# Hybrid layer stack: retention, neighbourhood, state-space and sparse attention with feed-forwards

A Trainium2 kernel in raw Bass, and a series of changes to it. Each change is traced through the code, then its result is given.

The kernel carries a 256 by 1024 activation through three mixing blocks (retention with neighbourhood attention, a state-space scan, and gated attention branches), with feed-forward layers between them. The sync queue streams weight slots into a ring of `raw` buffers, and each slot is split into a high and a low part so that `three` can sum three matmuls per product. Most intermediate tensors are column ranges of one SBUF tensor, `arena`, cut out by `view`; ranges of different stages overlap on purpose. Matmul results go through the eight banks of `PS` and are evacuated by the scalar and vector engines. Ordering is by hand-counted semaphores: `done` records a count, `at` waits for it, and `build` runs twice so that the second pass knows every count.

## The inputs

The reference program's inputs, by name, type and shape:

~~~text
x: float32 [1, 256, 1024]
norm_mix_pre: float32 [2, 1024]
norm_mix_post: float32 [2, 1024]
norm_ffn_pre: float32 [2, 1024]
norm_ffn_post: float32 [2, 1024]
ab_w_in: float32 [1, 1024, 3584]
ab_ret_decay_logit: float32 [1, 2, 8]
ab_ret_gn_g: float32 [1, 512]
ab_na_rpb: float32 [1, 8, 15, 31]
ab_w_out: float32 [1, 1024, 1024]
c_w_in: float32 [1, 1024, 5184]
c_conv_w: float32 [1, 5, 3072]
c_conv_b: float32 [1, 3072]
c_dt_bias: float32 [1, 2, 32]
c_a_log: float32 [1, 2, 32]
c_d_skip: float32 [1, 32]
c_norm_g: float32 [1, 2048]
c_w_out: float32 [1, 2048, 1024]
ffn_w_up: float32 [2, 1024, 5632]
ffn_conv_w: float32 [2, 3, 5632]
ffn_conv_b: float32 [2, 5632]
ffn_w_down: float32 [2, 2816, 1024]
norm_w_2: float32 [1, 1024]
w_in_2: float32 [1, 1024, 5912]
q_norm_a_2: float32 [1, 64]
k_norm_a_2: float32 [1, 64]
q_norm_b_2: float32 [1, 64]
k_norm_cmp_2: float32 [1, 64]
k_norm_sel_2: float32 [1, 64]
k_norm_win_2: float32 [1, 64]
cmp_pos_k_2: float32 [1, 32, 64]
cmp_w1_k_2: float32 [1, 2048, 256]
cmp_w2_k_2: float32 [1, 256, 64]
cmp_pos_v_2: float32 [1, 32, 64]
cmp_w1_v_2: float32 [1, 2048, 256]
cmp_w2_v_2: float32 [1, 256, 64]
rel_bias_2: float32 [32, 16]
w_branch_a_2: float32 [1, 512, 1024]
w_branch_b_2: float32 [1, 512, 1024]
w_out_2: float32 [1, 1024, 1024]
~~~

## The kernel

This version passes the check below. Parts that the changes do not touch are left out, as marked.

~~~python
from contextlib import ExitStack
import numpy as np
import concourse.bass as bass
from concourse import mybir
ALU = mybir.AluOpType
ACT = mybir.ActivationFunctionType
F32 = mybir.dt.float32
F32R = mybir.dt.float32r
AXX = mybir.AxisListType.X
P = 128
S = 256
NT = S // P
D = 1024
KD = D // P
EPS = 1e-6
NEG = -1e30
DH = 64
NH = 8
FF = 2816
FI = FF // 256
SI = 2048
SG = 4
SHG = 8
XBC = SI + 2 * SG * P
CL, CS, NCMP = 32, 16, 15
GW = 64
NRAW, NHI, NLO = 4, 3, 3
SLOT = 2048
class Counts:
    def __init__(self, nc, ctx, known):
        self.nc, self.ctx, self.known = nc, ctx, known
        self.sems, self.count, self.marks = {}, {}, {}
    def sem(self, family):
        if family not in self.sems:
            self.sems[family] = self.ctx.enter_context(self.nc.semaphore(family))
            self.count[family] = 0
        return self.sems[family]
    def done(self, family, key=0, by=1):
        s = self.sem(family)
        self.count[family] += by
        assert (family, key) not in self.marks or by == 16, (family, key)
        self.marks[(family, key)] = self.count[family]
        return s, by
    def at(self, family, key=0):
        s = self.sem(family)
        if self.known is None:
            return s, max(1, self.marks.get((family, key), 1))
        return s, self.known[(family, key)]
def bc(ap, axis, n):
    a = ap.unsqueeze(axis)
    shape = list(a.shape)
    shape[axis] = n
    return a.to_broadcast(shape)
def shape_constants():
# ... lines 55 to 84 left out
    n_ = np.maximum(dd, 0)
    nf = np.maximum(n_, 16).astype(np.float32)
    large = 16 + (np.log(nf / np.float32(16)) / np.float32(np.log(64.0)) * np.float32(16)).astype(np.int32)
    bucket = np.where(n_ < 16, n_, np.minimum(large, 31))
    onehot = ((np.arange(32)[:, None] == bucket[None, :]) & (dd[None, :] >= 0)).astype(np.float32)
    negs = np.tile(np.where(dd >= 0, 0.0, NEG)[None, :], (16, 1)).astype(np.float32)
    return at, table, pfb, onehot, negs
CONST_AT, CONST_TABLE, CONST_PFB, CONST_ONEHOT, CONST_NEGS = shape_constants()
NCONST = CONST_TABLE.shape[1]
def vector_rows(I):
    r = lambda ap: ap.rearrange("(k p) -> k p", p=P)
    rows = []
    for l in range(2):
# ... lines 98 to 107 left out
    for l in range(2):
        for k in range(3):
            rows.append((f"fw{l}{k}", r(I["ffn_conv_w"][l, k])))
        rows.append((f"fb{l}", r(I["ffn_conv_b"][l])))
    return rows
def build(nc, I, out, known):
    ctx = ExitStack()
    with ctx:
        C = Counts(nc, ctx, known)
        done, at = C.done, C.at
        def sb(name, shape, dt=F32):
            return ctx.enter_context(nc.sbuf_tensor(name, shape, dt))
        PS = ctx.enter_context(nc.psum_tensor("PS", [P, 8, 512], F32))
# ... lines 121 to 132 left out
        col_at, n = {}, 0
        for name, ap in rows:
            k = ap.shape[0]
            if n % P + k > P:
                n += P - n % P
            col_at[name] = n
            n += k
        NR = -(-(n + 1) // P)
# ... lines 141 to 144 left out
        A = sb("arena", [P, 15000])
        def cc(name):
            a, b = CONST_AT[name]
            return cst[:, a:b]
        ident = cc("ident")
        def col(name, j=0):
            c = col_at[name] + j
            return cols[:, c:c + 1]
        slots, slot_no = [], {}
        def add(name, parts, width):
            slot_no[name] = len(slots)
            slots.append((parts, width))
        def wide(name, w, k0, c0, nk, nc_):
            add(name, [((nk, nc_, 0, nc_), w[k0 * P:(k0 + nk) * P, c0:c0 + nc_])], nk * nc_)
        def tm(name, w, c0, k0=0):
            for hf in range(2):
                wide((name, hf), w, k0 + 4 * hf, c0, 4, 512)
        def fm(name, w, c0, k0=0, j=0):
            wide((name, j), w, k0, c0, 8, 256)
        def dn(name, w, n, k0=0):
            for j in range(n):
                wide((name, j), w, k0 + 2 * j, 0, 2, 1024)
        def ffn_slots(l):
            up, down = I["ffn_w_up"][l], I["ffn_w_down"][l]
            for i in range(FI + 1):
                if i < FI:
                    wide(("G", l, i), up, 0, 256 * i, 8, 256)
                    wide(("V", l, i), up, 0, FF + 256 * i, 8, 256)
                if i >= 1:
                    wide(("D", l, i - 1), down, 2 * (i - 1), 0, 2, 1024)
# ... lines 175 to 186 left out
        cwin = I["c_w_in"][0]
        wide(("dt", 0), cwin, 0, SI + XBC, 8, 64)
        for g in range(SG):
            tm(("z", g), cwin, 512 * g)
# ... lines 191 to 198 left out
        KV = 2560
# ... lines 200 to 214 left out
        GM = KV + 792 + 512
        for n in range(2):
            tm(("GA", n), w2, GM + 512 * n)
            tm(("GB", n), w2, GM + D + 512 * n)
            wide((("YA", n), 0), I["w_branch_a_2"][0], 0, 512 * n, 4, 512)
            wide((("YB", n), 0), I["w_branch_b_2"][0], 0, 512 * n, 4, 512)
        dn("fo", I["w_out_2"][0], 4)
        NS = len(slots)
        def view(a, *shape):
            n = int(np.prod(shape))
            v = A[:, a:a + n]
            if len(shape) == 2:
                v = v.rearrange("p (a b) -> p a b", a=shape[0])
            elif len(shape) == 3:
                v = v.rearrange("p (a b c) -> p a b c", a=shape[0], b=shape[1])
            return v
        rqk = [view(1024 * i, NT, 512) for i in range(2)]
        nabias = view(0, NH, 6 * GW)
        rv, rg, nv = (view(3072 + 1024 * i, NT, 512) for i in range(3))
        rqT, rkT, nqT, nkT = (view(6144 + 1024 * i, 4, S) for i in range(4))
        pfb = view(10240, 2, 512)
        dcy = [view(11264 + 512 * i, 512) for i in range(2)]
        msc = [view(12288 + 512 * i, 512) for i in range(2)]
        spxs = {"ret": view(13400, 8, 16), "ssd": view(8448, 8, 128)}
        lg = A[:, 14500:14516]
        brow = A[:, 14516:14532]
        zt = [view(1024 * i, NT, 512) for i in range(2)]
        xs = [view(2048 + 1024 * i, NT, 512) for i in range(2)]
        bct = [view(4096 + 512 * i, 2, S) for i in range(2)]
        btm = view(5120, NT, P)
        vfb = view(5376, 2, NT, 512)
        vt = view(7424, 2, 512)
        am = [view(8448 + 512 * i, 4, P) for i in range(2)]
        ee = [view(9472 + 512 * i, 4, P) for i in range(2)]
        cvb = view(10496, 6, S)
        qk = view(12032, 2, NT, P)
        stt = view(12544, 2, 512)
        dtt = view(13568, 12, 64)
        ssx = view(14336, 0 or 1, 512)
        qaT, kaT, qbT = (view(1024 * i, 4, S) for i in range(3))
        va, za, zb = (view(3072 + 1024 * i, NT, 512) for i in range(3))
        kswT = view(6144, 4, S)
        vsw = view(7168, NT, 2, P)
        tb = view(7680, NH, S)
        sqb = view(9728, NT, 512)
        XC = [view(10752 + 512 * i, 16, 32) for i in range(2)]
        sc = [view(10752 + 512 * i, NT, S) for i in range(2)]
        pt = [view(11776 + 512 * i, 4, P) for i in range(2)]
        hid = view(12800, 2, 2, 32)
        hidr = view(12928, 2, P)
        vbd = view(13184, 8, DH)
        kcm = view(13696, 2, P)
        kcT = view(13952, 32)
        w2c = view(13984, 2, 2, DH)
        gb = view(14240, NT, 24)
        cpr = view(14300, NT, P)
        cpt = view(14560, NT, P)
        sg = [view(1024 * i, NT, 512) for i in range(2)]
        fac = [view(1024 * i, 4, S) for i in range(2)]
        fpr = [view(2048 + 512 * i, 2, S) for i in range(2)]
        rowb = view(0, NR + 1, P)
        oneh = A[0:32, 1024:1408]
        negs = A[0:16, 1408:1792]
        relb = A[0:32, 1792:1808]
        t5r = A[0:16, 13600:13984]
        chain = {}
        def link(eng, name, ins):
            chain[name] = chain.get(name, 0) + 1
            ins.then_inc(*done(name + "_chain", chain[name]))
            eng.wait_ge(*at(name + "_chain", chain[name]))
        def read(key):
            by_scalar = known is None or ("read_a", key) in known
            return at("read_a" if by_scalar else "read_v", key)
        toe = nc.dram_tensor("t5_rows", [16, P, 384], F32, kind="Internal").ap()
        narep = nc.dram_tensor("na_rows", [NH, GW, 465], F32, kind="Internal").ap()
        block = ctx.enter_context(nc.Block())
        @block.sync
        def _(sp):
            sp.dma_start(x[:, :, :], I["x"][0].rearrange("(t p) d -> p t d", p=P)).then_inc(*done("load_x", 0, 16))
            for n, (parts, width) in enumerate(slots):
                if n >= NRAW:
                    sp.wait_ge(*at("w_lo", n - NRAW))
                for (nk, nc_, a, b), src in parts:
                    dst = raw[n % NRAW][:, 0:nk * nc_].rearrange("p (k c) -> p k c", k=nk)[:, :, a:b]
                    sp.dma_start(dst, src.rearrange("(k p) c -> p k c", p=P))\
                        .then_inc(*done(f"w_raw{n % NRAW}", n, 16))
# ... lines 301 to 304 left out
        def _(pool):
            for n, (parts, width) in enumerate(slots):
                pool.wait_ge(*at("w_hi", n))
                if n >= NLO:
                    pool.wait_ge(*at("w_used", n - NLO))
                nc.gpsimd.tensor_tensor(wlo[n % NLO][:, 0:width], raw[n % NRAW][:, 0:width],
                                        whi[n % NHI][:, 0:width].bitcast(F32), ALU.subtract)\
                    .then_inc(*done("w_lo", n))
        @block.tensor
        def _(pe):
            mm = nc.tensor.matmul
            def three(o, wh, wl, ah, al, first, last, moving_w):
                if moving_w:
                    mm(o, ah, wh, start=first, stop=False)
                    mm(o, ah, wl, start=False, stop=False)
                    return mm(o, al, wh, start=False, stop=last)
                mm(o, wh, ah, start=first, stop=False)
                mm(o, wh, al, start=False, stop=False)
                return mm(o, wl, ah, start=False, stop=last)
            def slot_tm(name, b0, kt0, first, last, ncol=512, nk=4):
                n = slot_no[name]
# ... lines 326 to 333 left out
            def block_tm(name, b0):
                slot_tm((name, 0), b0, 0, True, False)
                slot_tm((name, 1), b0, 4, False, True)
            def slot_fm(name, b):
                n = slot_no[name]
                pe.wait_ge(*at("w_lo", n))
                h, l = whi[n % NHI], wlo[n % NLO]
                for m in range(2):
                    for k in range(KD):
                        c = k * 256 + m * P
                        i = three(PS[:, b, m * S:(m + 1) * S], h[:, c:c + P], l[:, c:c + P], Th[:, k, :], Tl[:, k, :],
                                  k == 0, k == KD - 1, False)
                i.then_inc(*done("w_used", n))
            def slot_dn(name, ah, al, first, last):
# ... lines 348 to 357 left out
            def tr(o, src, idn):
                return nc.tensor.transpose(o, src, idn)
            def to_T(name, src, nk, b0):
                for k in range(nk):
                    for t in range(NT):
                        i = tr(PS[:, b0 + k // 2, (k % 2) * S + t * P:(k % 2) * S + (t + 1) * P],
                               src[:, t, k * P:(k + 1) * P], ident)
                    i.then_inc(*done("turned", (name, k)))
            def norm_T(l):
                pe.wait_ge(*at("n_hn", (l, NT - 1)))
                to_T(("n", l), hn, KD, 0)
                pe.wait_ge(*at("T_lo", (("n", l), KD - 1)))
            def out_proj(name, n, kt_of):
                for j in range(n):
                    slot_dn((name, j), lambda k, t: Th[:, kt_of(2 * j + k), t * P:(t + 1) * P],
                            lambda k, t: Tl[:, kt_of(2 * j + k), t * P:(t + 1) * P], j == 0, j == n - 1)
# ... lines 374 to 390 left out
            pe.wait_ge(*at("load_t5"))
            mm(PS[0:16, 2, 0:384], relb, oneh, start=True, stop=True).then_inc(*done("set_up"))
            pe.wait_ge(*at("t5_sum"))
            pe.wait_ge(*at("cols"))
# ... lines 395 to 407 left out
            def ret_scores(h):
                b, k = (h % 2) * DH, h // 2
                if h >= 2:
                    pe.wait_ge(*at("r_m", h - 2))
                for s in range(NT):
                    i = mm(PS[:, 4 + h % 2, s * S:(s + 1) * S], rkT[b:b + DH, k, s * P:(s + 1) * P],
                           rqT[b:b + DH, k, :], start=True, stop=True)
                i.then_inc(*done("r_s", h))
            def ret_out(h):
                pe.wait_ge(*at("r_m", h))
                if h == 0:
                    pe.wait_ge(*read(("rv", 1)))
                for t in range(NT):
                    for s in range(NT):
                        i = mm(PS[:, 6 + t, h * DH:(h + 1) * DH],
                               msc[h % 2][:, s * S + t * P:s * S + (t + 1) * P],
                               rv[:, s, h * DH:(h + 1) * DH], start=s == 0, stop=s == NT - 1)
                i.then_inc(*done("r_pv", h))
# ... lines 426 to 439 left out
                def scores(i):
                    q, k, _, causal = heads[i]
                    if i >= 2:
                        pe.wait_ge(*at("a_sc", (tag, i - 2)))
                    for t in range(NT):
                        nk = P if causal and t == 0 else S
                        n = mm(PS[:, 4 + i % 2, t * S:t * S + nk], q(t), k(nk), start=True, stop=True)
                    n.then_inc(*done("a_s", (tag, i)))
                def turn(i):
                    causal = heads[i][3]
                    pe.wait_ge(*at("a_exp", (tag, i)))
                    if i >= 1:
                        pe.wait_ge(*at("a_pt", (tag, i - 1)))
                    for t in range(NT):
                        for c in range(1 if causal and t == 0 else 2):
                            n = tr(PS[:, 6, (2 * t + c) * P:(2 * t + c + 1) * P], sc[i % 2][:, t, c * P:(c + 1) * P], ident)
                    n.then_inc(*done("a_t", (tag, i)))
# ... lines 457 to 477 left out
            def operands(h, qT, kT, kk, v, causal):
                b = (h % 2) * DH
                return (lambda t: qT[b:b + DH, h // 2, t * P:(t + 1) * P], lambda nk: kT[b:b + DH, kk, 0:nk], v, causal)
            pe.wait_ge(*read(("nv", 1)))
            pe.wait_ge(*read(("nk", 1)))
            pe.wait_ge(*at("gn_c", 1))
            attention("na", [operands(h, nqT, nkT, h // 2, lambda c, h=h: nv[:, c, h * DH:(h + 1) * DH], False)
                             for h in range(NH)], lambda i: None)
            pe.wait_ge(*at("y0"))
# ... lines 487 to 493 left out
            pe.wait_ge(*at("T_lo", (("n", 2), KD - 1)))
            slot_tm(("dt", 0), 0, 0, True, True, 64, 8)
            pe.wait_ge(*at("la"))
            for j, (m, c, dr) in enumerate((("gt", 0, 0), ("lt", 1, 1), ("le", 1, 0), ("ge", 0, 1))):
                i = mm(PS[:, 4, 32 * j:32 * j + 32], cc(m), dtt[:, 2 + c, 32 * dr:32 * dr + 32], start=True, stop=True)
            i.then_inc(*done("cums"))
            def ssd_slot(g, j):
                if j == 0:
                    if g >= 1:
                        pe.wait_ge(*read((("bc", g - 1), 0)))
                    slot_tm((("z", g), 0), 0, 0, True, False)
                elif j == 1:
                    slot_tm((("z", g), 1), 0, 4, False, True)
                elif j in (2, 3):
                    if g >= 1:
                        pe.wait_ge(*read((("xs", g - 1), j - 2)))
                    slot_fm((("xs", g), j - 2), j)
                else:
                    pe.wait_ge(*read((("z", g), 1)))
                    slot_fm((("bc", g), 0), 0)
            def ssd(g):
                fill = (lambda j: ssd_slot(g + 1, j)) if g + 1 < SG else (lambda j: None)
                pe.wait_ge(*at("cv", (g, 1)))
# ... lines 517 to 527 left out
                for c in range(NT):
                    i = mm(PS[:, 6, S + c * P:S + (c + 1) * P], bct[g % 2][:, 0, c * P:(c + 1) * P],
                           bct[g % 2][:, 1, c * P:(c + 1) * P], start=True, stop=True)
                i.then_inc(*done("s_bq", g))
                fill(0)
                pe.wait_ge(*at("s_v", g))
                for r in range(2):
                    i = mm(PS[:, 4 + r, :], btm[:, r, :], vt[:, r, :], start=True, stop=True)
                i.then_inc(*done("s_st", g))
                fill(1)
                pe.wait_ge(*at("s_ste", g))
                for r in range(2):
                    c = 1 - r
                    i = mm(PS[:, 4 + r, :], bct[g % 2][:, 1, c * P:(c + 1) * P], stt[:, r, :], start=True, stop=True)
                i.then_inc(*done("s_yi", g))
                pe.wait_ge(*at("s_yie", g))
                def seg(u):
                    c, r, hf = u // 4, (u // 2) % 2, u % 2
                    pe.wait_ge(*at("s_am", (g, u)))
                    if u >= 2:
                        pe.wait_ge(*at("s_e", (g, u - 2)))
                    mm(PS[:, 4 + u % 2, :], cc("gt" if r == 0 else "lt"), am[u % 2][:, :, :],
                       start=True, stop=True).then_inc(*done("s_l", (g, u)))
                def diag(u):
                    c, r, hf = u // 4, (u // 2) % 2, u % 2
                    pe.wait_ge(*at("s_m", (g, u)))
                    for k in range(4):
                        h = 4 * hf + k
                        i = mm(PS[:, 7 - c, h * DH:(h + 1) * DH], ee[u % 2][:, k, :], vfb[:, r, c, h * DH:(h + 1) * DH],
                               start=u % 4 == 0 and k == 0, stop=False, skip_group_check=True)
                    i.then_inc(*done("s_pv", (g, u)))
                for u in range(9):
# ... lines 560 to 574 left out
            for g in range(SG):
                ssd(g)
            out_proj("mo1", 8, lambda k: (8 + k) % 16)
            norm_T(3)
# ... lines 579 to 582 left out
            def head_T(nm, a):
                pe.wait_ge(*read((nm, 1)))
                if a >= 2:
                    pe.wait_ge(*at("hT", (a - 2, 1)))
                to_T(nm, hn[:, :, 512 * (a % 2):512 * (a % 2) + 512], 4, 4 + 2 * (a % 2))
# ... lines 588 to 605 left out
            for a, nm in enumerate("kv"):
                pe.wait_ge(*at("x_lo", a))
                for j in range(2):
# ... lines 609 to 611 left out
                    for m in range(2):
                        for k in range(8):
                            c, kk = k * 256 + m * P, 8 * j + k
                            xh = Th[:, 8 + 2 * a:10 + 2 * a, :].rearrange("p a (b c) -> p (a b) c", c=32)[:, kk, :]
                            xl = Tl[:, 8 + 2 * a:10 + 2 * a, :].rearrange("p a (b c) -> p (a b) c", c=32)[:, kk, :]
                            i = three(PS[:, 4 + 2 * a + m, 0:32], h[:, c:c + P], l[:, c:c + P], xh, xl,
                                      kk == 0, kk == 15, False)
                    i.then_inc(*done("w_used", n))
            pe.wait_ge(*at("c_gelu", 0))
            pe.wait_ge(*at("load_w2"))
            for m in range(2):
                i = mm(PS[0:32, 4, 64:64 + DH], hid[:, 0, m, :], w2c[:, 0, m, :], start=m == 0, stop=m == 1)
            i.then_inc(*done("c_k"))
            pe.wait_ge(*at("c_rep"))
            for m in range(2):
                i = mm(PS[:, 5, 64:64 + DH], hidr[:, m, :], w2c[:, 1, m, :], start=m == 0, stop=m == 1)
            i.then_inc(*done("c_v"))
            pe.wait_ge(*at("c_kn"))
            tr(PS[:, 6, 0:32], kcm[0:32, 0, :], ident[0:32, 0:32]).then_inc(*done("c_kt"))
            pe.wait_ge(*at("c_kte"))
            pe.wait_ge(*at("c_vbd"))
            for t in range(NT):
                for h in range(NH):
                    b = (h % 2) * DH
                    a = 64 * t + 16 * (h // 2)
                    i = mm(PS[:, 4 + h % 2, a:a + 16], qbT[b:b + DH, h // 2, t * P:(t + 1) * P],
                           kcT[b:b + DH, 16 * (h // 4):16 * (h // 4) + 16], start=True, stop=True)
            i.then_inc(*done("c_s"))
            pe.wait_ge(*at("c_p"))
            for t in range(NT):
                i = tr(PS[:, 5, t * P:(t + 1) * P], cpr[:, t, :], ident)
            i.then_inc(*done("c_pt"))
            pe.wait_ge(*at("c_pte"))
            for t in range(NT):
                i = mm(PS[:, 6 + t, :], cpt[:, t, :], vbd[:, :, :], start=True, stop=True)
            i.then_inc(*done("c_o"))
            pe.wait_ge(*at("c_oe"))
            def g_blocks(n):
                for a, nm in enumerate(("GA", "GB")):
                    if n == 0:
                        pe.wait_ge(*read((("za", "zb")[a], 1)))
                    else:
                        pe.wait_ge(*read(((nm, n - 1), 1)))
                    block_tm((nm, n), 2 * a)
            def y_blocks(n):
                for a, nm in enumerate(("YA", "YB")):
                    if n:
                        pe.wait_ge(*at("mrg", (n - 1, a)))
                    slot_tm(((nm, n), 0), 4 + 2 * a, 8 + 4 * a, True, True)
# ... lines 661 to 663 left out
            pe.wait_ge(*at("a_o", ("moba", NH - 1)))
            attention("nsa", [operands(h, qbT, kswT, 2 * w + h // 4,
                                       lambda c, h=h, w=w: vsw[:, c, w, DH * (h // 4):DH * (h // 4) + DH], True)
                              for w in range(2) for h in range(NH)], lambda i: None)
# ... lines 668 to 679 left out
        def _(act):
# ... lines 681 to 691 left out
            def used(name):
                n = slot_no[name]
                high(n + 2)
                act.wait_ge(*at("w_used", n))
                high(n + 3)
            def sqrt_of(key, o, i, width):
                act.activation(o, i, ACT.Sqrt, scale=1.0 / width, bias=eps[0:o.shape[0], 0:1]).then_inc(*done("root", key))
            def T_hi(name, nk, kt0, b0, gains):
                for k in range(nk):
                    if k % 2 == 0:
                        act.wait_ge(*at("turned", (name, k + 1)))
                    src = PS[:, b0 + k // 2, (k % 2) * S:(k % 2 + 1) * S]
                    g = gains(k)
                    act.activation(Th[:, kt0 + k, :], src, ACT.Identity, scale=1.0 if g is None else g)\
                        .then_inc(*done("T_hi", (name, k)))
            def norm(l, gain):
                act.wait_ge(*at("n_ss", l))
                sqrt_of(("n", l), st[:, 2:4], st[:, 0:2], D)
                T_hi(("n", l), KD, 0, 0, lambda k: col(gain, k))
            def post(l, last, vec):
                used(last)
                for j in range(4):
                    i = act.activation(hn[:, j // 2, (j % 2) * 512:(j % 2 + 1) * 512], PS[:, 4 + j, :], ACT.Square,
                                       accum_out=st[:, 4 + j:5 + j])
                i.then_inc(*done("p_ss", l))
                act.wait_ge(*at("p_sum", l))
                sqrt_of(("p", l), st[:, 10:12], st[:, 8:10], D)
            def load_gpost(l):
                src = (I["norm_mix_post"], I["norm_ffn_post"])[l % 2][l // 2:l // 2 + 1, :]
                act.dma_start(gpost[:, :], src.to_broadcast([P, D])).then_inc(*done("load_gpost", l, 16))
# ... lines 722 to 742 left out
            act.dma_start(cst[:, :], I["const_table"]).then_inc(*done("load_cst", 0, 16))
            for name, ap in rows:
                c = col_at[name]
                act.dma_start(rowb[c % P:c % P + ap.shape[0], c // P, :], ap).then_inc(*done("load_rows", 0, 16))
            for j, nm in enumerate(("q_norm_a_2", "k_norm_a_2", "q_norm_b_2", "k_norm_sel_2", "k_norm_win_2", "k_norm_cmp_2")):
                act.dma_start(rowb[j:j + 1, NR, :].rearrange("p (r d) -> p r d", r=2),
# ... lines 749 to 762 left out
            act.wait_ge(*at("t5_sum"))
            act.dma_start(toe, bc(t5r, 1, P)).then_inc(*done("t5_out", 0, 16))
            act.dma_start(pfb[:, :, :], I["const_pfb"].rearrange("p (a b) -> p a b", a=2)).then_inc(*done("load_pfb", 0, 16))
            def softplus(key, neg, n):
                spx = spxs[key]
                act.wait_ge(*at("sp_x", key))
                act.activation(spx[:, 1, 0:n], spx[:, 0, 0:n], ACT.Abs).then_inc(*done("sp_abs", key))
                act.wait_ge(*at("sp_abs", key))
                act.activation(spx[:, 2, 0:n], spx[:, 1, 0:n], ACT.Exp, scale=-1.0).then_inc(*done("sp_exp", key))
                act.wait_ge(*at("sp_u", key))
                act.activation(spx[:, 4, 0:n], spx[:, 3, 0:n], ACT.Ln).then_inc(*done("sp_ln", key))
            norm(0, "mix0")
            softplus("ret", True, 16)
            high(2)
            def copy_block(nm, dst, b0, scale=1.0, func=ACT.Copy):
                for t in range(NT):
                    if func == ACT.Copy:
                        i = act.activation(dst[:, t, :], PS[:, b0 + t, :], func, scale=scale)
                    else:
                        i = act.activation(dst[:, t, :], PS[:, b0 + t, :], func)
                    i.then_inc(*done("read_a", (nm, t)))
            def copy_fm(nm, dst, b0, scale=1.0):
                for j in range(2):
                    used((nm, j))
                    act.activation(dst[:, 2 * j:2 * j + 2, :], PS[:, b0 + j, :].rearrange("p (a b) -> p a b", a=2),
                                   ACT.Copy, scale=scale).then_inc(*done("read_a", (nm, j)))
            used(("rk", 1))
            high(slot_no[("rv", 0)] + 2)
            used(("rv", 1))
            copy_block("rv", rv, 0)
            for a, nm in enumerate(("rq", "rk")):
                for j in range(2):
                    act.wait_ge(*at("turned", (nm, 2 * j + 1)))
                    act.activation((rqT, rkT)[a][:, 2 * j:2 * j + 2, :],
                                   PS[:, 4 + 2 * a + j, :].rearrange("p (a b) -> p a b", a=2),
                                   ACT.Copy, scale=(1.0, DH ** -0.5)[a]).then_inc(*done("rT", (nm, j)))
            act.wait_ge(*at("na_rows"))
            act.wait_ge(*at("t5_out"))
            for h in range(NH):
                for q in range(2):
                    src = bass.AP(narep.tensor, h * GW * 465 + (5 - q) * 31 + 15, [[464, GW], [31, 6], [1, GW]])
                    act.dma_start(nabias[q * GW:(q + 1) * GW, h, :].rearrange("p (a b) -> p a b", a=6), src)\
                        .then_inc(*done("load_na", 0, 16))
            copy_fm("nq", nqT, 2, DH ** -0.5)
            for h in range(NH):
                act.wait_ge(*at("r_arg", h))
                act.activation(dcy[h % 2], dcy[h % 2], ACT.Exp).then_inc(*done("r_d", h))
                if h == 4:
                    copy_fm("nk", nkT, 0)
            used(("nv", 1))
            copy_block("nv", nv, 2)
            for t in range(NT):
                act.wait_ge(*at("gn_c", t))
                act.activation(A[:, 11264 + 512 * t:11776 + 512 * t], hn[:, t, 0:512], ACT.Square).then_inc(*done("gn_sq", t))
            act.wait_ge(*at("gn_ss"))
            sqrt_of("gn", st[:, 48:64], st[:, 32:48], DH)
            used(("rg", 1))
            copy_block("rg", rg, 0, func=ACT.Silu)
            def attention(tag, n, causal):
# ... lines 822 to 841 left out
            high(slot_no[("rg", 1)] + 3)
            attention("na", NH, False)
            T_hi("y0", KD, 8, 0, lambda k: col("gn", k) if k < 4 else None)
            post(0, ("mo0", 3), 0)
# ... lines 846 to 854 left out
            act.dma_start(dtt[:, 6, 0:32], I["c_d_skip"].to_broadcast([P, 32])).then_inc(*done("load_ssd", 0, 16))
            used(("dt", 0))
            softplus("ssd", False, 128)
            act.wait_ge(*at("load_ssd"))
            act.activation(dtt[:, 5, :], dtt[:, 5, :], ACT.Exp).then_inc(*done("ssd_a"))
            act.wait_ge(*at("cums"))
            act.activation(dtt[:, 8:10, :], PS[:, 4, 0:128].rearrange("p (a b) -> p a b", a=2), ACT.Exp).then_inc(*done("ex"))
            def ssd_evac(g, j):
# ... lines 863 to 867 left out
                elif j in (2, 3, 4):
# ... lines 869 to 882 left out
                    act.activation(dst, cvb[:, 2 * (j - 2):2 * (j - 2) + 2, :], ACT.Silu).then_inc(*done("cv", (g, j - 2)))
            def ssd(g):
                fill = (lambda j: ssd_evac(g + 1, j)) if g + 1 < SG else (lambda j: None)
                act.wait_ge(*at("s_xt", g))
# ... lines 887 to 900 left out
                    act.activation(ee[u % 2][:, :, :], PS[:, 4 + u % 2, :].rearrange("p (a b) -> p a b", a=4), ACT.Exp)\
                        .then_inc(*done("s_e", (g, u)))
                    if u in (2, 4, 6):
                        fill(1 + u // 2)
                act.wait_ge(*at("s_ss", g))
                sqrt_of(("s", g), st[:, 98:100], st[:, 96:98], 512)
                T_hi(("y", g), 4, (8 + 4 * g) % 16, 4, lambda k: col("ssdn", 4 * g + k))
            for j in range(5):
                ssd_evac(0, j)
            for g in range(SG):
                ssd(g)
            post(2, ("mo1", 7), 2)
            norm(3, "ffn1")
            load_gpost(3)
            ffn(1)
            post(3, ("D", 1, FI - 1), 3)
            norm(4, "sec")
            def load_tb(k):
                for h in range(NH):
                    src = bass.AP(toe.tensor, (NH * k + h) * P * 384 + 127, [[383, P], [1, S]])
                    act.dma_start(tb[:, h, :], src).then_inc(*done("load_tb", k, 16))
            load_tb(0)
            for a, nm in enumerate("kv"):
                act.dma_start(w2c[:, a, :, :], I["cmp_w2_" + nm + "_2"][0].rearrange("(m p) d -> p m d", p=P))\
                    .then_inc(*done("load_w2", 0, 16))
            def head_norm(nm, b0):
                used((nm, 1))
                for t in range(NT):
                    if t == 0 and nm != "qa":
                        act.wait_ge(*at("q_ss", {"ka": "qa", "qb": "ka", "ksv": "qb"}[nm]))
                    act.activation(sqb[:, t, :], PS[:, b0 + t, :], ACT.Square).then_inc(*done("q_sq", (nm, t)))
                if nm == "ksv":
                    for t in range(NT):
                        v = PS[:, b0 + t, :].rearrange("p (w c d) -> p w c d", w=2, c=2)[:, :, 1, :]
                        act.activation(vsw[:, t, :, :], v, ACT.Copy).then_inc(*done("vsw", t))
                act.wait_ge(*at("q_ss", nm))
                sqrt_of(("q", nm), st[:, 120:136], st[:, 104:120], DH)
            def head_T(nm, a, dst, gains):
                for j in range(2):
                    act.wait_ge(*at("turned", (nm, 2 * j + 1)))
                    act.activation(dst[:, 2 * j:2 * j + 2, :], PS[:, 4 + 2 * (a % 2) + j, :].rearrange("p (a b) -> p a b", a=2),
                                   ACT.Identity, scale=cols[:, gains[j]:gains[j] + 1]).then_inc(*done("hT", (a, j)))
            head_norm("qa", 0)
# ... lines 944 to 949 left out
            used(("vc", 0))
            head_T("qb", 2, qbT, (qn + 7, qn + 7))
            for a in range(2):
                act.wait_ge(*at("x_c", a))
# ... lines 954 to 983 left out
            def g_evac(n):
                for a, nm in enumerate(("GA", "GB")):
                    used(((nm, n), 1))
                    if n:
                        act.wait_ge(*at("mrg", (n - 1, a)))
                    copy_block((nm, n), sg[a], 2 * a, func=ACT.Sigmoid)
# ... lines 990 to 997 left out
        def _(dve):
            tt, ts, stt3 = nc.vector.tensor_tensor, nc.vector.tensor_scalar, nc.vector.scalar_tensor_tensor
            lk = lambda ins: link(dve, "dve", ins)
            def T_lo(name, nk, kt0, b0, gains):
                for k in range(nk):
                    if k % 2 == 0:
                        dve.wait_ge(*at("T_hi", (name, k + 1)))
                    src = PS[:, b0 + k // 2, (k % 2) * S:(k % 2 + 1) * S]
                    g = gains(k)
                    stt3(out=Tl[:, kt0 + k, :], in0=src, scalar=1.0 if g is None else g,
                         in1=Th[:, kt0 + k, :].bitcast(F32), op0=ALU.mult, op1=ALU.subtract)\
                        .then_inc(*done("T_lo", (name, k)))
# ... lines 1010 to 1032 left out
            def taps(dst, src, ws, shift):
                n = S - abs(shift)
                a, b = (-shift, 0) if shift < 0 else (0, shift)
                return stt3(out=dst[:, a:a + n], in0=src[:, b:b + n], scalar=ws, in1=dst[:, a:a + n], op0=ALU.mult, op1=ALU.add)
            def ffn(l):
                for i in range(FI):
# ... lines 1039 to 1058 left out
            def softplus(key, n, dst):
                w = lambda k: spxs[key][:, k, 0:n]
                dve.wait_ge(*at("sp_exp", key))
                ts(w(3), w(2), 1.0, None, ALU.add).then_inc(*done("sp_u", key))
# ... lines 1063 to 1077 left out
            dve.wait_ge(*at("load_t5"))
            tt(t5r, PS[0:16, 2, 0:384], negs, ALU.add).then_inc(*done("t5_sum"))
            dve.wait_ge(*at("cols_act"))
            dve.wait_ge(*at("t5_sum"))
# ... lines 1082 to 1085 left out
            dve.wait_ge(*at("load_dl"))
            ts(spxs["ret"][:, 0, 0:16], brow, -1.0, None, ALU.mult).then_inc(*done("sp_x", "ret"))
            dve.wait_ge(*at("sp_x", "ret"))
            softplus("ret", 16, lg)
            lk(ts(lg, lg, -1.0, None, ALU.mult))
# ... lines 1091 to 1107 left out
            def decay(h):
                if h >= 2:
                    dve.wait_ge(*at("r_m", h - 2))
                lk(ts(dcy[h % 2], pfb[:, 1, :], lg[:, 8 + h:9 + h], None, ALU.mult))
                stt3(out=dcy[h % 2], in0=pfb[:, 0, :], scalar=lg[:, h:h + 1], in1=dcy[h % 2], op0=ALU.mult, op1=ALU.add)\
                    .then_inc(*done("r_arg", h))
# ... lines 1114 to 1150 left out
                def finish(j):
                    dve.wait_ge(*at("a_v", (tag, j)))
                    s = 80 + 2 * (j % 4)
                    lk(nc.vector.reciprocal(st[:, s + 8:s + 10], st[:, s:s + 2]))
                    write(j, st[:, s + 8:s + 10], PS[:, 7, (j % 4) * P:(j % 4 + 1) * P].rearrange("p (t d) -> p t d", t=NT))\
                        .then_inc(*done("a_o", (tag, j)))
# ... lines 1157 to 1173 left out
            def na_write(j, rc, o):
                return tt(hn[:, :, 512 + DH * j:512 + DH * (j + 1)], o, bc(rc, 2, DH), ALU.mult)
# ... lines 1176 to 1182 left out
            dve.wait_ge(*at("load_ssd"))
            dve.wait_ge(*at("w_used", slot_no[("dt", 0)]))
            for t in range(NT):
                i = tt(spxs["ssd"][:, 0, 64 * t:64 * t + 64], PS[:, t, 0:64], dtt[:, 4, :], ALU.add)
            i.then_inc(*done("sp_x", "ssd"))
            dve.wait_ge(*at("sp_x", "ssd"))
            nc.vector.memset(ssx[:, 0, 0:1], 0.0).then_inc(*done("dt_in"))
            softplus("ssd", 128, dtt[:, 0:2, :].rearrange("p a b -> p (a b)"))
# ... lines 1191 to 1206 left out
            def hb(v, n=8):
                return v.rearrange("p (h d) -> p h d", h=n)
            def decay_rows(g, u):
                c, r, hf = u // 4, (u // 2) % 2, u % 2
                if u >= 2:
                    dve.wait_ge(*at("s_l", (g, u - 2)))
                a0 = 32 * r + 8 * g + 4 * hf
                tt(am[u % 2][:, :, :], bc(cc("le" if r == 0 else "ge"), 1, 4), bc(dtt[:, 2 + c, a0:a0 + 4], 2, P), ALU.mult)\
                    .then_inc(*done("s_am", (g, u)))
            def ssd(g):
                fill = (lambda j: ssd_conv(g + 1, j)) if g + 1 < SG else (lambda j: None)
                X = xs[g % 2]
# ... lines 1219 to 1278 left out
            for g in range(SG):
                ssd(g)
            post(2)
            norm(3, "ffn1")
# ... lines 1283 to 1308 left out
            def windows(a, b):
                lk(nc.vector.memset(XC[a][:, :, :], 0.0))
                pos = cols[:, col_at[("posk", "posv")[a]]:col_at[("posk", "posv")[a]] + 16]
                for g in range(2):
                    for r in range(2):
                        base = PS[64 * r:64 * r + 64, b, g * S + r:g * S + r + 1]
                        src = bass.AP(base.tensor, base.offset, [list(base.ap[0]), [2, 16], [16, NCMP]])
                        i = tt(XC[a][64 * r:64 * r + 64, :, 16 * g:16 * g + NCMP], src,
                               bc(pos[64 * r:64 * r + 64, :], 2, NCMP), ALU.add)
# ... lines 1318 to 1368 left out
            def moba_write(j, rc, o):
                return tt(hn[:, :, DH * j:DH * (j + 1)], o, bc(rc, 2, DH), ALU.mult)
            def nsa_write(j, rc, o):
                w, h = j // NH, j % NH
                lk(tt(rc, rc, gates(1 + w)[:, :, h], ALU.mult))
                for t in range(NT):
                    ob = hn[:, t, 512 + DH * h:512 + DH * (h + 1)]
                    i = stt3(out=ob, in0=o[:, t, :], scalar=rc[:, t:t + 1], in1=ob, op0=ALU.mult, op1=ALU.add)
                return i
            tbias = lambda i, t: tb[:, i % NH, P:S] if t == 0 else tb[:, i % NH, :]
            attention("moba", NH, tbias, True, moba_write)
# ... lines 1380 to 1395 left out
                    lk(i)
                    if a == 1:
                        for t in range(NT):
                            o = hn[:, t, 512 * n:512 * n + 512]
                            i = tt(o, o, sg[1][:, t, :], ALU.add)
                        lk(i)
                    nc.vector.memset(st[:, 154:155], 0.0).then_inc(*done("mrg", (n, a)))
            T_lo("mrg", KD, 0, 0, lambda k: None)
            dve.wait_ge(*at("w_used", slot_no[("fo", 3)]))
            for t in range(NT):
                for hf in range(2):
                    o = x[:, t, 512 * hf:512 * hf + 512]
                    i = tt(o, o, PS[:, 4 + 2 * t + hf, :], ALU.add)
            i.then_inc(*done("x", (5, NT - 1)))
        return C.marks
_INS = ["x", "norm_mix_pre", "norm_mix_post", "norm_ffn_pre", "norm_ffn_post", "ab_w_in", "ab_ret_decay_logit",
        "ab_ret_gn_g", "ab_na_rpb", "ab_w_out", "c_w_in", "c_conv_w", "c_conv_b", "c_dt_bias", "c_a_log", "c_d_skip",
        "c_norm_g", "c_w_out", "ffn_w_up", "ffn_conv_w", "ffn_conv_b", "ffn_w_down", "norm_w_2", "w_in_2",
        "q_norm_a_2", "k_norm_a_2", "q_norm_b_2", "k_norm_cmp_2", "k_norm_sel_2", "k_norm_win_2", "cmp_pos_k_2",
        "cmp_w1_k_2", "cmp_w2_k_2", "cmp_pos_v_2", "cmp_w1_v_2", "cmp_w2_v_2", "rel_bias_2", "w_branch_a_2",
        "w_branch_b_2", "w_out_2"]
def kernel(**inputs):
    import numpy as _np
    import concourse.bacc as _bacc
    from concourse import mybir as _mybir
    from concourse.bass_utils import run_bass_kernel_spmd as _run
    arrays = {f"in_{n}_dram": _np.ascontiguousarray(inputs[n]) for n in _INS}
    for n, a in (("const_table", CONST_TABLE), ("const_pfb", CONST_PFB), ("const_onehot", CONST_ONEHOT),
                 ("const_negs", CONST_NEGS)):
        arrays[f"in_{n}_dram"] = a
    known = None
    for _ in range(2):
        nc = _bacc.Bacc("TRN2", target_bir_lowering=False, num_devices=1)
        handles = {name[3:-5]: nc.dram_tensor(name, a.shape, _mybir.dt.from_np(a.dtype), kind="ExternalInput").ap()
                   for name, a in arrays.items()}
        out = nc.dram_tensor("out_0_dram", (1, S, D), _mybir.dt.float32, kind="ExternalOutput").ap()
        known = build(nc, handles, out, known)
    r = _run(nc, [arrays], core_ids=[0])
    return r.results[0]["out_0_dram"]
~~~

## The check

Each version is built for the chip and then run in the instruction-level simulator with its race detector on. The run must end, and the outputs must be finite and agree with the reference within bounds. A version can fail by a data race (a PSUM bank conflict among them), a semaphore race, a deadlock, NaN or inf, wrong values, a read of memory that it has not written, or a refusal by the build. The simulator fills memory that was never written with NaN and refuses most reads of bytes that still belong to an earlier tile.

## Change 1, to the kernel above

~~~diff
--- before.py
+++ after.py
@@ -797,7 +797,6 @@
                                    PS[:, 4 + 2 * a + j, :].rearrange("p (a b) -> p a b", a=2),
                                    ACT.Copy, scale=(1.0, DH ** -0.5)[a]).then_inc(*done("rT", (nm, j)))
             act.wait_ge(*at("na_rows"))
-            act.wait_ge(*at("t5_out"))
             for h in range(NH):
                 for q in range(2):
                     src = bass.AP(narep.tensor, h * GW * 465 + (5 - q) * 31 + 15, [[464, GW], [31, 6], [1, GW]])
~~~

The change removes the scalar queue's wait on `t5_out` that stood between the wait on `na_rows` and the loads into `nabias`. Two things are to be checked: whether the bytes of `t5r` stay unchanged until the store to `toe` has read them, and whether that store is ordered to complete before `load_tb` reads `toe`.

`t5r` lies at columns 13600–13984. `nabias` ends at 3072, so the loads that lost their wait never touch it; `msc` ends at 13312 and `spxs["ret"]` at 13528. The views over these columns are `dtt` and, in the last block, `vbd`, `kcm` and `kcT`. The scalar queue loads `dtt[:, 6, 0:32]` after it has waited for every `r_arg`, and `decay` raises `r_arg` after reading `pfb`. The `pfb` load directly follows the store, and its 128 partitions use 16 engines. The passing kernel orders `decay` behind that load, and the diff leaves this alone. The Trainium skill's page "DMA: Bandwidth & Descriptors" says that an engine's semaphore increment lands only after every earlier write of that engine. A completed `pfb` load therefore means a completed store, and `t5r` has been read.

`load_tb(0)` stands further down the same queue, behind `act.wait_ge(*at("load_ssd"))`. The `dtt[:, 6, 0:32]` load counts into `load_ssd` from 16 engines, and the wait asks for the full count. Each engine's share of the store has landed in `toe` before its increment.

Verdict: it passes the check.

Result: the version passed the check.

## Change 2, to the kernel above

This one passes the check and is taken as given; a later change starts from it.

~~~diff
--- before.py
+++ after.py
@@ -919,6 +919,7 @@
                 for h in range(NH):
                     src = bass.AP(toe.tensor, (NH * k + h) * P * 384 + 127, [[383, P], [1, S]])
                     act.dma_start(tb[:, h, :], src).then_inc(*done("load_tb", k, 16))
+            act.wait_ge(*at("t5_out"))
             load_tb(0)
             for a, nm in enumerate("kv"):
                 act.dma_start(w2c[:, a, :, :], I["cmp_w2_" + nm + "_2"][0].rearrange("(m p) d -> p m d", p=P))\
@@ -1414,21 +1415,23 @@
         "q_norm_a_2", "k_norm_a_2", "q_norm_b_2", "k_norm_cmp_2", "k_norm_sel_2", "k_norm_win_2", "cmp_pos_k_2",
         "cmp_w1_k_2", "cmp_w2_k_2", "cmp_pos_v_2", "cmp_w1_v_2", "cmp_w2_v_2", "rel_bias_2", "w_branch_a_2",
         "w_branch_b_2", "w_out_2"]
+def program(arrays, known):
+    import concourse.bacc as _bacc
+    from concourse import mybir as _mybir
+    nc = _bacc.Bacc("TRN2", target_bir_lowering=False, num_devices=1)
+    handles = {}
+    for name, a in arrays.items():
+        handles[name[3:-5]] = nc.dram_tensor(name, a.shape, _mybir.dt.from_np(a.dtype), kind="ExternalInput").ap()
+    out = nc.dram_tensor("out_0_dram", (1, S, D), _mybir.dt.float32, kind="ExternalOutput").ap()
+    return nc, build(nc, handles, out, known)
 def kernel(**inputs):
     import numpy as _np
-    import concourse.bacc as _bacc
-    from concourse import mybir as _mybir
     from concourse.bass_utils import run_bass_kernel_spmd as _run
     arrays = {f"in_{n}_dram": _np.ascontiguousarray(inputs[n]) for n in _INS}
     for n, a in (("const_table", CONST_TABLE), ("const_pfb", CONST_PFB), ("const_onehot", CONST_ONEHOT),
                  ("const_negs", CONST_NEGS)):
         arrays[f"in_{n}_dram"] = a
-    known = None
-    for _ in range(2):
-        nc = _bacc.Bacc("TRN2", target_bir_lowering=False, num_devices=1)
-        handles = {name[3:-5]: nc.dram_tensor(name, a.shape, _mybir.dt.from_np(a.dtype), kind="ExternalInput").ap()
-                   for name, a in arrays.items()}
-        out = nc.dram_tensor("out_0_dram", (1, S, D), _mybir.dt.float32, kind="ExternalOutput").ap()
-        known = build(nc, handles, out, known)
+    _, known = program(arrays, None)
+    nc, _ = program(arrays, known)
     r = _run(nc, [arrays], core_ids=[0])
     return r.results[0]["out_0_dram"]
~~~

## Change 3, on top of change 2

~~~diff
--- before.py
+++ after.py
@@ -797,7 +797,6 @@
                                    PS[:, 4 + 2 * a + j, :].rearrange("p (a b) -> p a b", a=2),
                                    ACT.Copy, scale=(1.0, DH ** -0.5)[a]).then_inc(*done("rT", (nm, j)))
             act.wait_ge(*at("na_rows"))
-            act.wait_ge(*at("t5_out"))
             for h in range(NH):
                 for q in range(2):
                     src = bass.AP(narep.tensor, h * GW * 465 + (5 - q) * 31 + 15, [[464, GW], [31, 6], [1, GW]])
@@ -919,7 +918,6 @@
                 for h in range(NH):
                     src = bass.AP(toe.tensor, (NH * k + h) * P * 384 + 127, [[383, P], [1, S]])
                     act.dma_start(tb[:, h, :], src).then_inc(*done("load_tb", k, 16))
-            act.wait_ge(*at("t5_out"))
             load_tb(0)
             for a, nm in enumerate("kv"):
                 act.dma_start(w2c[:, a, :, :], I["cmp_w2_" + nm + "_2"][0].rearrange("(m p) d -> p m d", p=P))\
~~~

The change removes both scalar-queue waits on `t5_out`, the one before the `nabias` loads and the one before `load_tb(0)`. Two things are to be checked: whether the store to `toe` is ordered to complete before the loads into `tb` read it, and whether nothing overwrites `t5r` before that store has read it.

The store to `toe` and the loads of `load_tb(0)` are issued by the same scalar queue. The store's outermost dimension is 16, so it runs on 16 engines. Between the two the queue issues `act.dma_start(dtt[:, 6, 0:32], ...)`, 128 partitions and again 16 engines, and stops at `act.wait_ge(*at("load_ssd"))` for the full count. By the Trainium skill's page "DMA: Bandwidth & Descriptors", each engine consumes descriptors in ring order, and its semaphore increment lands only after all its earlier writes. A full `load_ssd` therefore covers all 16 shares of the store, and the `tb` loads read a finished `toe`.

`t5r` occupies columns 13600–13984. `nabias` ends at 3072 and `spxs["ret"]` at 13528; `dtt`, 13568–14336, is the state-space layer's, and `vbd`, `kcm` and `kcT` come in the last block. The `dtt[:, 6, 0:32]` load follows the loop over `act.wait_ge(*at("r_arg", h))`. `decay` raises `r_arg` after reading `pfb`, a read that the version it starts from orders behind the `pfb` load. That load was issued right after the store on 16 engines, so its increments landed behind the store's writes, and `t5r` had been read.

Verdict: it passes the check.

Result: the version passed the check.

## Change 4, to the kernel above

~~~diff
--- before.py
+++ after.py
@@ -633,8 +633,7 @@
             for t in range(NT):
                 for h in range(NH):
                     b = (h % 2) * DH
-                    a = 64 * t + 16 * (h // 2)
-                    i = mm(PS[:, 4 + h % 2, a:a + 16], qbT[b:b + DH, h // 2, t * P:(t + 1) * P],
+                    i = mm(PS[:, 4, t * P + 16 * h:t * P + 16 * h + 16], qbT[b:b + DH, h // 2, t * P:(t + 1) * P],
                            kcT[b:b + DH, 16 * (h // 4):16 * (h // 4) + 16], start=True, stop=True)
             i.then_inc(*done("c_s"))
             pe.wait_ge(*at("c_p"))
~~~

The change writes the compressed-branch scores of all eight heads to bank 4 of `PS`, at column `t * P + 16 * h`, where they had alternated between banks 4 and 5 by head parity. Two things are to be checked: whether the consumer of `c_s` reads each head where it is now written, and whether matmuls from partition starts 0 and 64 never write that bank at the same time.

`c_s` is raised by the last of the loop's 16 matmuls. The removed lines put head `h` in bank `4 + h % 2` at column `64 * t + 16 * (h // 2)`; the new line puts it in bank 4 at `t * P + 16 * h`. The diff changes no reader, so the consumer of `c_s` still takes odd heads from bank 5, which this loop no longer writes. Those scores would be wrong, but that consumer starts only after all the matmuls, and the second place breaks among them.

`b = (h % 2) * DH` starts the operands of even heads at partition 0 and of odd heads at partition 64, so neighbouring matmuls use different row tiles. At `t = 0` head 0 writes columns 0–15 of bank 4 and head 1 columns 16–31, both on all 128 partitions. The waits on `c_kte` and `c_vbd` stand before the loop and order neither against the other. The Trainium skill's page "PSUM — Partial Sum Buffer" says that different row tiles may not access one bank at once, and that four or more fp32 columns raise a collision. Disjoint columns give no protection: the writes collide in bank 4.

Verdict: it fails with a data race.

Result: the version failed with a data race.

~~~text
PsumBankConflict: PSUM bank conflict (core 0): PE WRITE(PS) and the earlier PE WRITE(PS) both use PSUM bank 4, partitions 0-31, and nothing orders them: the earlier instruction is PE instruction #5394 and engine PE is only synchronized with PE instructions through #5393. PSUM collision: two Tensor Engine matmuls from different row tiles (stationary operands at SBUF partitions 0 and 64, tiling mode 64x128) write the same PSUM bank quadrant (partitions 0-127 and 0-127) without ordering. The PE array runs different row tiles of one tiling mode concurrently; on trn2 this is NRT error 1004 (PSUM_COLLISION) at 4 or more fp32 columns per matmul and silently wrong sums at 1-2 columns. Order the two with a semaphore wait, or put them on different banks. (neuron-cc's scheduler fences such pairs, in a pass concourse does not run; Tile serializes the accesses to each PSUM bank.)
[cut]
~~~
